# A change to a kernel

A Trainium2 kernel in raw Bass. Each change is traced through the code before it is run; then its result is given, and at the end why.

## The inputs

From the reference program:

~~~python
D_MODEL = 1024
BATCH = 1
SEQ = 256
DEPTH = 1
N_META = 16
D_MIX = 2 * D_MODEL
SSD_HEAD_DIM = 64
SSD_HEADS = 24
D_SSD = SSD_HEADS * SSD_HEAD_DIM
SSD_GROUPS = 4
SSD_STATE = 128
SSD_CONV = 4
SSD_CHUNK = 128
D_XBC = D_SSD + 2 * SSD_GROUPS * SSD_STATE
D_SC = D_MIX - D_SSD
SC_CONV = 3
D_IN = D_SSD + D_XBC + SSD_HEADS + 3 * D_SC
PEER_HEADS = 8
PEER_KEYS = 128
PEER_EXPERTS = PEER_KEYS * PEER_KEYS
PEER_TOPK = 16
PEER_QDIM = 256
PEER_HALF = PEER_QDIM // 2
PEER_BLOCK = 512
EPS = 1e-6
DEPTH_2 = 2
N_A_LAYERS = DEPTH_2 // 2
N_B_LAYERS = DEPTH_2 - N_A_LAYERS
HG_EXPAND = 128
HG_HEADS = D_MODEL // HG_EXPAND
HG_DV = D_MODEL // HG_HEADS
HG_CHUNK = 32
ATT_HEAD_DIM = 64
ATT_Q_HEADS = D_MODEL // ATT_HEAD_DIM
ATT_KV_HEADS = 2
ATT_GROUP = ATT_Q_HEADS // ATT_KV_HEADS
WINDOW = 128
D_FF = 2816
CONV_WIDTH = 3
F32 = jnp.float32
_drawn_inputs = setup_inputs
def setup_inputs(seed=0):
    out = dict(first_inputs(seed))
    for name, value in second_inputs(seed + 1).items():
        if name != "x":
            out[name + "_2"] = value
    return out
def setup_inputs(seed=0):
    import zlib
    import numpy as np
    out = dict(_drawn_inputs(seed))
    spreads = {}
    factors = {'hg_norm_2': 3.036,
     'hg_lb_logits_2': 7.027,
     'hg_out_norm_2': 5.064,
     'kv_norm_2': 8.0,
     'attn_norm_2': 8.0,
     'attn_sinks_2': 83.793,
     'ffn_norm_2': 2.838,
     'ffn_conv_b_2': 4.368,
     'final_norm_2': 22.842}
    for name, (base, spread) in spreads.items():
        noise = np.random.default_rng([zlib.crc32(name.encode()), seed]).standard_normal(out[name].shape)
        drawn = base * np.exp(spread * noise) if base else spread * noise
        out[name] = __import__('jax').numpy.asarray(drawn.astype(out[name].dtype))
    for name, factor in factors.items():
        out[name] = (out[name] * factor).astype(out[name].dtype)
    return out
~~~

## The kernel

This version passes the check below. Parts that the changes do not touch are left out, as marked.

~~~python
from contextlib import ExitStack
import numpy as np
import concourse.bass as bass
from concourse import mybir
F32 = mybir.dt.float32
F32R = mybir.dt.float32r
U32 = mybir.dt.uint32
BF16 = mybir.dt.bfloat16
ACT = mybir.ActivationFunctionType
ALU = mybir.AluOpType
AX = mybir.AxisListType
P = 128
D = 1024
KT = D // P
SEQ = 256
TT = SEQ // P
META = 16
TM = META + SEQ
EPS = 1e-6
# ... lines 20 to 26 left out
PH, TOPK = 8, 16
KEYS = 128
HG_H = 8
# ... lines 30 to 39 left out
N_V = N_U + KEYS
N_HG = N_V + KEYS
N_HGO = N_HG + 32
# ... lines 43 to 47 left out
RING = 4
AHEAD = 3
# ... lines 50 to 59 left out
LEVELS = (64, 32, 16, 8, 4, 2, 1, 0)
TAB_TRIU, TAB_DIST, TAB_LEVEL = 0, P, P + 3 * P
NTAB = TAB_LEVEL + len(LEVELS) * P
class Chain:
    def __init__(self, eng, sem):
        self.eng, self.sem, self.n, self.dyn = eng, sem, 0, 0
# ... lines 66 to 70 left out
    def link(self, ins):
        self.inc(ins)
        self.wait()
def steps(eng, count, unroll, body, chain=None, per=0):
    full = count // unroll
    if full >= 2:
        start = chain.n if chain else 0
        with eng.Fori(0, full) as i:
            for r in range(unroll):
                if chain:
                    chain.dyn = i * (per * unroll)
                    before = chain.n
# ... lines 83 to 93 left out
def build(nc, t):
    ctx = ExitStack()
    with ctx:
# ... lines 97 to 100 left out
        raw = sb("raw", RING * 1024)
# ... lines 102 to 105 left out
        yhi = sb("yhi", 2 * SEQ, F32R)
        ylo = sb("ylo", 2 * SEQ, F32R)
        h = sb("h", TT * D)
        vec = sb("vec", NVEC)
        ident = sb("ident", P)
        iota = sb("iota", P)
        tiny = sb("tiny", 64)
        arena = sb("arena", 32768)
        bank = [ctx.enter_context(nc.psum_tensor(f"bank{i}", [P, 512], F32)) for i in range(8)]
        def V(name, i=0, n=1):
            o = VEC[name][0]
            if isinstance(i, int):
                return vec[:, o + i:o + i + n]
            return vec[:, bass.ds(i + o, n)]
# ... lines 120 to 128 left out
        hi_ready = sem("hi_ready")
        lo_ready = sem("lo_ready")
        slabs_done = sem("slabs_done")
# ... lines 132 to 136 left out
        y_hi = sem("y_hi")
        y_lo = sem("y_lo")
# ... lines 139 to 149 left out
        S = {}
        def s(name):
            if name not in S:
                S[name] = sem(name)
            return S[name]
# ... lines 155 to 157 left out
        def at(n0, i, r, U):
# ... lines 159 to 165 left out
        def load(sp, n0, i, r, U):
            if n0 + r >= RING:
                sp.wait_ge(lo_ready, at(n0, i, r, U) - RING + 1)
# ... lines 169 to 173 left out
        def split_hi(act, n0, i, r, U):
            if isinstance(i, int) and at(n0, i, r, U) >= N_SLABS:
                return
            q = slot(n0, r)
            act.wait_ge(raw_ready[q], (rounds(n0, i, r, U) + 1) * 16)
            act.wait_ge(slabs_done, at(n0, i, r, U) + 1)
            nc.scalar.activation(whi[:, q * 1024:(q + 1) * 1024], raw[:, q * 1024:(q + 1) * 1024],
                                 ACT.Copy).then_inc(hi_ready, 1)
        def split_lo(dve, n0, i, r, U):
            if isinstance(i, int) and at(n0, i, r, U) >= N_SLABS:
                return
            q = slot(n0, r)
            dve.wait_ge(hi_ready, at(n0, i, r, U) + 1)
            nc.vector.tensor_tensor(wlo[:, q * 1024:(q + 1) * 1024], raw[:, q * 1024:(q + 1) * 1024],
                                    whi[:, q * 1024:(q + 1) * 1024].bitcast(F32), ALU.subtract)\
                .then_inc(lo_ready, 1)
        def up(pe, n0, u0, i, r, U, T, t0=0, Tall=SEQ, uU=None, between=None, x_ready=None):
# ... lines 191 to 205 left out
            last.then_inc(slabs_done, 1)
        def up_tokens(pe, n0, u0, i, r, U):
            n, u = at(n0, i, r, U), at(u0, i, r, U)
# ... lines 209 to 211 left out
            for tt in range(TT):
                for k in range(KT):
                    w = slice(q * 1024 + k * P, q * 1024 + (k + 1) * P)
                    x = slice(k * SEQ + tt * P, k * SEQ + (tt + 1) * P)
                    o = bank[b][:, tt * P:(tt + 1) * P]
                    nc.tensor.matmul(o, xhi[:, x], whi[:, w], start=k == 0, stop=False)
# ... lines 218 to 229 stand in the diff
                    nc.tensor.matmul(o, xhi[:, x], wlo[:, w], start=False, stop=False)
                    last = nc.tensor.matmul(o, xlo[:, x], whi[:, w], start=False, stop=k == KT - 1)
            last.then_inc(slabs_done, 1)
        def down_half(o, y, nh, q, first):
            w = slice(q * 1024 + nh * 512, q * 1024 + (nh + 1) * 512)
            nc.tensor.matmul(o, yhi[:, y], whi[:, w], start=first, stop=False, skip_group_check=True)
            nc.tensor.matmul(o, yhi[:, y], wlo[:, w], start=False, stop=False, skip_group_check=True)
            return nc.tensor.matmul(o, ylo[:, y], whi[:, w], start=False, stop=True, skip_group_check=True)
        def down(pe, n0, d0, i, r, U, dU=None, dr=None, first=False):
            dU, dr = (U if dU is None else dU), (r if dr is None else dr)
            n, d = at(n0, i, r, U), at(d0, i, dr, dU)
            q, yq = slot(n0, r), (d0 + dr) % 2
            pe.wait_ge(lo_ready, n + 1)
            pe.wait_ge(y_lo, d + 1)
            for tt in range(TT):
                y = slice(yq * SEQ + tt * P, yq * SEQ + (tt + 1) * P)
                for nh in range(2):
                    last = down_half(bank[4 + 2 * tt + nh][:, :], y, nh, q, first)
            last.then_inc(slabs_done, 1)
        def down_last(pe, n, d):
            for tt in range(TT):
                for z in range(2):
                    q, yq = slot(n + z, 0), (d + z) % 2
                    if tt == 0:
                        pe.wait_ge(lo_ready, n + z + 1)
                        pe.wait_ge(y_lo, d + z + 1)
                    y = slice(yq * SEQ + tt * P, yq * SEQ + (tt + 1) * P)
                    for nh in range(2):
                        last = down_half(bank[4 + 2 * tt + nh][:, :], y, nh, q, False)
                        if z and 2 * tt + nh < 3:
                            last.then_inc(bank_done, 1)
                    if tt:
                        last.then_inc(slabs_done, 1)
# ... lines 263 to 269 left out
        D_V = 16
        D_HGO = D_V + KEYS
# ... lines 272 to 282 left out
        def first_norm_sums(act):
# ... lines 284 to 290 left out
            nc.scalar.activation(RT, MS, ACT.Sqrt).then_inc(rt_done, 1)
        def first_norm_scale(dve):
            dve.wait_ge(ss_done, 3)
            nc.vector.tensor_scalar(MS, SS, 1.0 / D, EPS, ALU.mult, ALU.add).then_inc(ms_done, 1)
            dve.wait_ge(rt_done, 1)
            nc.vector.reciprocal(RS, RT).then_inc(rs_done, 1)
# ... lines 297 to 306 left out
        def first_norm_pe(pe):
            pe.wait_ge(nt_done, 3)
            for j in range(KT):
# ... lines 310 to 312 left out
                for tt in range(TT):
                    last = nc.tensor.transpose(o[:, META + tt * P:META + (tt + 1) * P],
                                               nt[:, tt * D + j * P:tt * D + (j + 1) * P], ident[:, :])
                last.then_inc(tr_done, 1)
        def first_norm_hi(act):
            for j in range(KT):
                act.wait_ge(tr_done, j + 1)
                nc.scalar.activation(xhi[:, j * TM:(j + 1) * TM], bank[j][:, 0:TM], ACT.Copy,
                                     scale=V("g_mix", j)).then_inc(nhi_done, 1)
        def first_norm_lo(dve):
            for j in range(KT):
                x = slice(j * TM, (j + 1) * TM)
                dve.wait_ge(nhi_done, j + 1)
                nc.vector.scalar_tensor_tensor(out=xlo[:, x], in0=bank[j][:, 0:TM], scalar=V("g_mix", j),
                                               in1=xhi[:, x].bitcast(F32), op0=ALU.mult,
# ... lines 328 to 334 stand in the diff
            return a in (T_HG, T_OUT)
        def ss_base(a):
            return 3 * a + (3 if a > T_HG else 0)
        def v_base(a):
# ... lines 339 to 343 left out
        def turn_dve(dve, a, row=None):
            def add(b):
                if b < 3:
                    dve.wait_ge(bank_done, 3 * a + b + 1)
                else:
                    dve.wait_ge(slabs_done, D_END[a] + RING)
                q = slice(b * 512, (b + 1) * 512)
                old = H_OLD if a == T_HG else h
                nc.vector.tensor_tensor(h[:, q], old[:, q], bank[4 + b][:, :], ALU.add).then_inc(h_done, 1)
# ... lines 353 to 362 left out
            if a == T_HG:
                dve.wait_ge(turn_ss, ss_base(a) + 2)
                nc.vector.scalar_tensor_tensor(out=TV[:, 0:1], in0=TSS[:, 0:1], scalar=EPS, in1=TSS[:, 1:2],
                                               op0=ALU.mult, op1=ALU.add).then_inc(turn_v, 1)
# ... lines 367 to 369 left out
            nc.vector.reciprocal(TRS[:, 0:1], TRT[:, 0:1]).then_inc(turn_rs, 1)
# ... lines 371 to 374 left out
            if a == T_HG:
                nc.vector.tensor_tensor(TW, TSS[:, 2:4], TSS[:, 4:6], ALU.add).then_inc(s("turn_w"), 1)
                dve.wait_ge(s("turn_w"), 1)
                nc.vector.scalar_tensor_tensor(out=TV[:, 1:2], in0=TW[:, 0:1], scalar=EPS, in1=TW[:, 1:2],
                                               op0=ALU.mult, op1=ALU.add).then_inc(turn_v, 1)
            else:
                nc.vector.tensor_tensor(TV[:, 1:2], TSS[:, 2:3], TSS[:, 4:5], ALU.add).then_inc(turn_v, 1)
            dve.wait_ge(turn_rt, 2 * a + 2)
            nc.vector.reciprocal(TRS[:, 1:2], TRT[:, 1:2]).then_inc(turn_rs, 1)
# ... lines 384 to 386 left out
        def turn_act(act, a):
# ... lines 388 to 395 left out
            bias = EPS2 if a == T_HG else V("eps")
# ... lines 397 to 404 left out
            nc.scalar.activation(TRT[:, 0:1], TV[:, 0:1] if a == T_HG else TSS[:, 0:1], ACT.Sqrt,
                                 scale=1.0 / D, bias=bias).then_inc(turn_rt, 1)
# ... lines 407 to 417 left out
        TURN_BANK = ((2, 0), (3, 0), (4, 0), (4, 1), (5, 0), (5, 1), (6, 0), (6, 1))
        def turned(j):
            b, half = TURN_BANK[j]
# ... lines 421 to 446 left out
        def turn_lo(dve, a, gain, again=0):
            for j in range(KT):
# ... lines 449 to 451 left out
                nc.vector.scalar_tensor_tensor(out=xlo[:, x], in0=turned(j), scalar=V(gain, j),
                                               in1=xhi[:, x].bitcast(F32), op0=ALU.mult,
                                               op1=ALU.subtract).then_inc(nlo_done, 1)
        def y_act(act, n0, d0, i, r, U, src, prev):
            d = at(d0, i, r, U)
            yq = (d0 + r) % 2
            act.wait_ge(slabs_done, at(n0, i, r, U) - prev + 1 + RING)
            nc.scalar.activation(yhi[:, yq * SEQ:(yq + 1) * SEQ], src, ACT.Copy).then_inc(y_hi, 1)
        def y_dve(dve, d0, i, r, U, src):
            yq = (d0 + r) % 2
            dve.wait_ge(y_hi, at(d0, i, r, U) + 1)
            nc.vector.tensor_tensor(ylo[:, yq * SEQ:(yq + 1) * SEQ], src,
                                    yhi[:, yq * SEQ:(yq + 1) * SEQ].bitcast(F32), ALU.subtract)\
                .then_inc(y_lo, 1)
# ... lines 466 to 494 left out
        assert c.at <= 32768
        CHUNK = (slice(0, META), slice(META, META + P), slice(META + P, TM))
        CW = (META, P, P)
        def xbc(k):
            return XBC[:, k * TM:(k + 1) * TM]
        def dve_setup(dve, chain):
# ... lines 501 to 506 stand in the diff
            up(pe, 0, 0, 0, 0, 4, TM, 0, TM, x_ready=0)
            steps(pe, XBC_T, 4, lambda i, r: up(pe, 1, 1, i, r, 4, TM, 0, TM))
        def sc_slab(m):
# ... lines 510 to 514 left out
        def z_act(act, j):
            act.wait_ge(slabs_done, N_Z + j + 1 + RING)
            if j == 0:
                act.wait_ge(up_evac, N_Z + 2)
            nc.scalar.activation(ZS[:, j * SEQ:(j + 1) * SEQ], bank[(N_Z + j) % 2][:, 0:SEQ], ACT.Silu)\
                .then_inc(up_evac, 1)
        def sc_act(act, m):
            n, j = sc_slab(m), m // 3
            split_hi(act, n + AHEAD, 0, 0, 4)
            if m % 3 == 0:
                act.wait_ge(slabs_done, n + 1 + RING)
# ... lines 526 to 528 left out
                nc.scalar.activation(SCC, bank[n % 2][:, 0:TM], ACT.Copy).then_inc(up_evac, 1)
        def sc_dve(dve, chain, m):
            n, j = sc_slab(m), m // 3
            split_lo(dve, n + AHEAD, 0, 0, 4)
            if m % 3 == 1:
                dve.wait_ge(slabs_done, n + 1 + RING)
# ... lines 535 to 542 left out
                nc.vector.scalar_tensor_tensor(
                    out=CV[:, 0:SEQ], in0=PR[:, META - 2:TM - 2], scalar=V("sc_w", 3 * j),
                    in1=CV[:, 0:SEQ], op0=ALU.mult, op1=ALU.add).then_inc(s("sc_prod"), 1)
            if m % 3 == 2:
                dve.wait_ge(s("sc_prod"), j + 1)
                dve.wait_ge(slabs_done, n + 1 + RING)
                nc.vector.tensor_tensor(Y[:, j * SEQ:(j + 1) * SEQ], CV[:, 0:SEQ],
                                        bank[n % 2][:, META:TM], ALU.mult).then_inc(up_evac, 1)
        def act_in_proj(act, chain):
# ... lines 552 to 560 left out
            def first(n0, i, r):
# ... lines 562 to 565 left out
                nc.scalar.activation(CV[:, b * TM:(b + 1) * TM], bank[b][:, 0:TM], ACT.Identity,
                                     scale=V("conv_w", (n - 1) * 4 + 3), bias=V("conv_b", n - 1))\
# ... lines 568 to 582 left out
        def dve_in_proj(dve, chain):
# ... lines 584 to 593 left out
            def conv(i, r):
# ... lines 595 to 598 left out
                for sh in (1, 2, 3):
                    ins = nc.vector.scalar_tensor_tensor(
# ... lines 601 to 612 left out
        def dve_ssd(dve, chain):
# ... lines 614 to 624 left out
                ins = nc.vector.tensor_tensor_scan(ACS[a, CHUNK[c]], V("one")[a, :].to_broadcast([HEADS, CW[c]]),
                                                   AT[a, CHUNK[c]], 0.0, ALU.mult, ALU.add)
# ... lines 627 to 664 left out
            def decay_differences(k):
                c, g, hh = 1 + k // 8, (k // 2) % 4, k % 2
# ... lines 667 to 684 left out
            for k in range(4 * GROUPS):
                m, hh = k // 2, k % 2
# ... lines 687 to 768 left out
        def pe_ssd(pe):
# ... lines 770 to 778 left out
            nc.tensor.matmul(bank[7][:, 0:HEADS], V("one")[a, :].to_broadcast([HEADS, P]), LDG[a, :],
                             start=True, stop=True).then_inc(s("elb_mm"), 1)
# ... lines 781 to 812 left out
            def half_r(k):
                c, g, hh = 1 + k // 8, (k // 2) % 4, k % 2
# ... lines 815 to 835 left out
            for k in range(4 * GROUPS):
                m, hh = k // 2, k % 2
# ... lines 838 to 930 left out
        def down_act(act, n0, d0, count, src):
            y_act(act, n0, d0, 0, 0, 4, col(src, 0, 0, 4), 2)
            def step(i, r):
                y_act(act, n0 + 1, d0 + 1, i, r, 4, col(src, i, r + 1, 4), 2)
                split_hi(act, n0 + AHEAD, i, r, 4)
            steps(act, count - 1, 4, step)
        def down_dve(dve, n0, d0, count, src):
            y_dve(dve, d0, 0, 0, 4, col(src, 0, 0, 4))
            def step(i, r):
                y_dve(dve, d0 + 1, i, r, 4, col(src, i, r + 1, 4))
                split_lo(dve, n0 + AHEAD, i, r, 4)
            steps(dve, count - 1, 4, step)
        def down_pe(pe, n0, d0, count):
            down(pe, n0, d0, 0, 0, 4, first=True)
            steps(pe, count - 3, 4, lambda i, r: down(pe, n0 + 1, d0 + 1, i, r, 4))
            down_last(pe, n0 + count - 2, d0 + count - 2)
# ... lines 947 to 974 left out
        def dve_wout(dve):
            def normed(k):
                y = YS[:, k * SEQ:(k + 1) * SEQ]
                g = k // GT
                nc.vector.scalar_tensor_tensor(out=y, in0=y, scalar=V("ssd_norm", k),
                                               in1=bank[2 + g // 2][:, (g % 2) * SEQ:(g % 2 + 1) * SEQ],
                                               op0=ALU.mult, op1=ALU.mult).then_inc(s("y_normed"), 1)
# ... lines 982 to 1018 left out
        GATE = c(TT * PH * TOPK)
        GSUM = c(TT * PH)
        G = arena
# ... lines 1022 to 1078 left out
        def act_peer(act, chain):
# ... lines 1080 to 1117 left out
            def g_out(i, r):
                act.wait_ge(s("hot_free"), (i * 4 + r) * TPS + TPS + TPS)
                n = (i * 4 + r) * TPS
                g3 = G[:, :].rearrange("p (k t) -> p t k", t=SEQ)
# ... lines 1122 to 1132 left out
            def y_step(n0, d0, i, r):
                d = at(d0, i, r, 4)
                yq = (d0 + r) % 2
# ... lines 1136 to 1144 left out
        def dve_peer(dve, chain):
# ... lines 1146 to 1149 left out
            def half(tt, hs):
# ... lines 1151 to 1205 left out
            def gates():
                dve.wait_ge(s("gate_e"), 1)
                g3 = GATE.rearrange("p (h k) -> p h k", k=TOPK)
# ... lines 1209 to 1264 left out
            def prod_lo(k0, i, r):
                yq = (D_V + k0 + r) % 2
# ... lines 1267 to 1306 left out
        def sp_peer_loads(sp):
# ... lines 1308 to 1323 left out
            def store(i, r):
                load(sp, N_U + lead, i, r, 4)
                sp.wait_ge(up_evac, at(U_U, i, r, 4) + 1 + 2)
# ... lines 1327 to 1335 left out
            def fetch(k0, i, r):
                q = (k0 + r + 3) % 4
                sp.wait_ge(y_new, at(k0, i, r, 4))
# ... lines 1339 to 1366 left out
        FG, QQ, KK, CUM, VT, GS = (c(HG_H * SEQ) for _ in range(6))
        QK = [c(HG_H * SEQ), c(HG_H * SEQ)]
        PP = c(HG_H * SEQ)
        CR = c(HG_H * P)
        MASK = c(len(LEVELS) * P)
        ONR = c(P)
# ... lines 1373 to 1432 stand in the diff
            split_hi(act, N_HG - 1 + AHEAD, 0, 0, 4)
            nc.scalar.activation(TR1[:, 0:1], TSS[:, 0:1], ACT.Sqrt, scale=1.0 / D, bias=V("eps"))\
                .then_inc(s("x2_rt"), 1)
            nc.scalar.activation(TR1[:, 1:2], TW[:, 0:1], ACT.Sqrt, scale=1.0 / D, bias=V("eps"))\
# ... lines 1437 to 1439 left out
            for j in range(8):
                split_hi(act, N_HG + j + AHEAD, 0, 0, 4)
                act.wait_ge(slabs_done, N_HG + j + 1 + RING)
                nc.scalar.activation(FG[:, j * SEQ:(j + 1) * SEQ], bank[(U_HG + j) % 2][:, 0:SEQ], ACT.Sigmoid)\
                    .then_inc(up_evac, 1)
            for j in range(8):
                split_hi(act, N_HG + 8 + j + AHEAD, 0, 0, 4)
# ... lines 1447 to 1452 stand in the diff
                    act.wait_ge(slabs_done, N_HG + 8 + j + 1 + RING)
                    nc.scalar.activation(QQ[:, j * SEQ:(j + 1) * SEQ], bank[(U_HG + j) % 2][:, 0:SEQ], ACT.Silu)\
# ... lines 1455 to 1497 stand in the diff
            turn_dve(dve, T_HG, G_FINAL)
            turn_lo(dve, T_HG, "hg_norm")
            split_lo(dve, N_HG - 1 + AHEAD, 0, 0, 4)
            l0, l1 = V("lb_logits", 0, 8), V("lb_logits", 8, 8)
            chain.link(nc.vector.tensor_tensor(LBM, l0, l1, ALU.max))
            nc.vector.tensor_tensor(LBE[:, 0:8], l0, LBM, ALU.subtract).then_inc(s("lb_x"), 1)
            nc.vector.tensor_tensor(LBE[:, 8:16], l1, LBM, ALU.subtract).then_inc(s("lb_x"), 1)
            dve.wait_ge(s("lb_e"), 1)
            chain.link(nc.vector.tensor_tensor(LBS, LBE[:, 0:8], LBE[:, 8:16], ALU.add))
            chain.link(nc.vector.reciprocal(LBS, LBS))
            chain.link(nc.vector.tensor_tensor(LB, LBE[:, 0:8], LBS, ALU.mult))
            chain.link(nc.vector.tensor_scalar(LB1, LB, -1.0, 1.0, ALU.mult, ALU.add))
            def forget(j):
# ... lines 1511 to 1515 left out
                nc.vector.tensor_scalar(KK[:, f], FG[:, f], 1.0, -float(P) ** -0.5, ALU.subtract, ALU.mult)\
                    .then_inc(s("keys"), 1)
# ... lines 1518 to 1530 left out
            for j in range(8):
                split_lo(dve, N_HG + 8 + j + AHEAD, 0, 0, 4)
                if j < 4:
                    if j == 0:
                        dve.wait_ge(up_evac, U_HG + 8 + 2)
                    dve.wait_ge(slabs_done, N_HG + 8 + j + 1 + RING)
                    nc.vector.tensor_copy(QQ[:, j * SEQ:(j + 1) * SEQ], bank[(U_HG + j) % 2][:, 0:SEQ])\
                        .then_inc(up_evac, 1)
                if j == 3:
                    dve.wait_ge(s("logf"), 1)
                    for hd in range(HG_H):
# ... lines 1542 to 1566 stand in the diff
                        bank[4 + b][:, :].rearrange("p (c t) -> p c t", t=P)).then_inc(s("level_out"), 1)
# ... lines 1568 to 1635 stand in the diff
        SG = c(2 * SEQ)
        YB = c(2 * SEQ)
        def ffn_steps(f, body, z=0):
            n0, u0, d0 = FFN[f][:3]
# ... lines 1640 to 1657 left out
        def act_ffn(act, f):
# ... lines 1659 to 1663 left out
            def body(n, u, d, i, j, first=False):
# ... lines 1665 to 1667 left out
                act.wait_ge(slabs_done, n + i * 12 + 1 + RING)
                act.wait_ge(silu_done, cb + x + 1)
                nc.scalar.activation(CVF[:, b * SEQ:(b + 1) * SEQ], bank[u % 2][:, 0:SEQ], ACT.Identity,
                                     scale=V(f"fconv_w{f}", x * 3 + 2), bias=V(f"fconv_b{f}", x))\
# ... lines 1672 to 1679 left out
                if first:
                    act.wait_ge(slabs_done, n0)
                else:
                    act.wait_ge(slabs_done, n + i * 12 + RING)
                yq = d % 2
# ... lines 1685 to 1688 left out
        def dve_ffn(dve, f, chain):
# ... lines 1690 to 1694 left out
            def body(n, u, d, i, j, first=False):
# ... lines 1696 to 1699 left out
                for sh in (1, 2):
                    ins = nc.vector.scalar_tensor_tensor(
# ... lines 1702 to 1715 left out
                yq = d % 2
# ... lines 1717 to 1838 left out
        def dve_attn(dve, chain):
# ... lines 1840 to 1869 left out
            def divide(g):
# ... lines 1871 to 1874 left out
                nc.vector.reciprocal(RD[:, b8], RD[:, b8]).then_inc(s("sum_inv"), 1)
# ... lines 1876 to 1908 left out
        def dve_block2(dve, chain):
            dve_hgrn(dve, chain)
            dve_ffn(dve, 0, chain)
            dve_attn(dve, chain)
            dve_ffn(dve, 1, chain)
# ... lines 1914 to 1920 stand in the diff
                normalise(nc.gpsimd, pool, g)
        def sp_block2(sp):
            done = N_V + KEYS + RING + AHEAD
            steps(sp, N_SLABS - done, 4, lambda i, r: load(sp, done, i, r, 4))
        @block.sync
        def _(sp):
# ... lines 1927 to 1929 left out
            sp.dma_start(ident[:, :], t["ident"]).then_inc(vec_in, 16)
            sp.dma_start(iota[:, :], t["iota"]).then_inc(vec_in, 16)
            for n in range(RING):
# ... lines 1933 to 1940 left out
        def _(pe):
            pe.sem_inc(slabs_done, RING)
# ... lines 1943 to 2060 left out
~~~

## The check

Each version is built for the chip and then run in the instruction-level simulator with its race detector on. The run must end, and the outputs must be finite and agree with the reference within bounds. A version can fail by a data race, a semaphore race, a deadlock, NaN or inf, wrong values, a read of memory that it has not written, or a refusal by the build. The simulator fills memory that was never written with NaN and refuses most reads of bytes that still belong to an earlier tile.

## Change 1, to the kernel above

~~~diff
--- before.py
+++ after.py
@@ -218,12 +218,14 @@
                     nc.tensor.matmul(o, xlo[:, x], whi[:, w], start=False, stop=False)
                     last = nc.tensor.matmul(o, xhi[:, x], wlo[:, w], start=False, stop=k == KT - 1)
             last.then_inc(slabs_done, 1)
-        def up_wide(pe, n0, k):
+        def up_wide(pe, n0, k, bank_free=None):
             q = slot(n0 + k, 0)
             pe.wait_ge(lo_ready, n0 + k + 1)
             for tt in range(TT):
                 x = slice(k * SEQ + tt * P, k * SEQ + (tt + 1) * P)
                 for nh in range(2):
+                    if bank_free is not None:
+                        pe.wait_ge(bank_free, 2 * tt + nh + 1)
                     o = bank[2 * tt + nh][:, :]
                     w = slice(q * 1024 + nh * 512, q * 1024 + (nh + 1) * 512)
                     nc.tensor.matmul(o, xhi[:, x], whi[:, w], start=k == 0, stop=False)
@@ -328,7 +330,7 @@
                                                op1=ALU.subtract).then_inc(nlo_done, 1)
         TSS, TW, TV = tiny[:, 32:38], tiny[:, 38:40], tiny[:, 40:42]
         TRT, TRS, TR1 = tiny[:, 42:44], tiny[:, 44:46], tiny[:, 46:48]
-        EPS2 = tiny[:, 48:49]
+        EPS2, LEAST = tiny[:, 48:49], tiny[:, 49:50]
         UT = arena[:, 7 * D + 7 * HG_H * SEQ:7 * D + 8 * HG_H * SEQ]
         JUNK_U = arena[:, 5 * D:7 * D]
         def gained(a):
@@ -501,6 +503,7 @@
             nc.vector.memset(tiny[:, :], 0.0).then_inc(s("setup"), 1)
             dve.wait_ge(s("setup"), 1)
             nc.vector.memset(EPS2, EPS * EPS).then_inc(s("eps2"), 1)
+            nc.vector.memset(LEAST, 1e-37).then_inc(s("eps2"), 1)
         def pe_in_proj(pe):
             first_norm_pe(pe)
             pe.wait_ge(nlo_done, 2)
@@ -1373,60 +1376,92 @@
         LBE = c(16)
         LBM, LBS, LB, LB1 = (c(8) for _ in range(4))
         OSS, OMS, ORT, ORS = (c(16) for _ in range(4))
-        OO, OSQ, OT = QK[0], QK[1], QQ
-        O_ORDER = (0, 2, 1, 3)
+        ONC = c(1)
+        CKN = c(HG_H * SEQ)
+        OO, OSQ = QK[0], QK[1]
+        LEVEL_ORDER = (8, 0, 1, 2, 3, 4, 5, 6, 7)
+        AFTER = {8: (2,), 0: (3, 4), 1: (5,), 2: (6, 7), 3: (8,), 4: (9, 10), 5: (11,), 6: (12, 13), 7: (14, 15)}
+        PLACE_OF = {x: at for at, x in enumerate(LEVEL_ORDER)}
+        def span_of(x):
+            return ((P,) + LEVELS[:-1])[x]
         def pe_hgrn(pe):
             turn_pe(pe, T_HG)
             up(pe, N_HG, U_HG, 0, 0, 4, SEQ, x_ready=lo_base(T_HG))
             steps(pe, 15, 4, lambda i, r: up(pe, N_HG + 1, U_HG + 1, i, r, 4, SEQ))
+            def wide(k):
+                up_wide(pe, N_HG + 16 + k // 8 * 8, k % 8, s("v_out") if k == 8 else None)
             def level(x):
+                before = LEVEL_ORDER[PLACE_OF[x] - 1] if PLACE_OF[x] else None
                 if x < 8:
                     pe.wait_ge(s("qk_q"), x + 1)
-                    pe.wait_ge(s("qk_k"), x + 1)
-                if x:
-                    pe.wait_ge(s("level_out"), 4 * x)
+                    pe.wait_ge(s("e_k"), x + 1)
+                def bank_free(b):
+                    if before is not None:
+                        pe.wait_ge(s("level_out"), 4 * PLACE_OF[x] - 4 + (4 if before == 0 else b + 1))
                 qk = QK[x % 2]
                 if x == 0:
                     for hd in range(HG_H):
+                        if hd % 4 == 0:
+                            bank_free(hd // 4)
                         nc.tensor.matmul(bank[4 + hd // 4][:, (hd % 4) * P:(hd % 4 + 1) * P],
                                          qk[:, hd * SEQ:hd * SEQ + P], qk[:, hd * SEQ + P:(hd + 1) * SEQ],
                                          start=True, stop=True).then_inc(s("level_mm"), 2)
                     return
                 for hc in range(2 * HG_H):
+                    if hc % 4 == 0:
+                        bank_free(hc // 4)
                     q = slice(hc * P, (hc + 1) * P)
                     a, b = (KK[:, q], QQ[:, q]) if x == 8 else (qk[:, q], qk[:, q])
                     nc.tensor.matmul(bank[4 + hc // 4][:, (hc % 4) * P:(hc % 4 + 1) * P], a, b,
                                      start=True, stop=True).then_inc(s("level_mm"), 1)
+            pe.wait_ge(s("onr_in"), 16)
+            nc.tensor.transpose(bank[7][:, 0:P], ONR, ident[:, :]).then_inc(s("onr_tr"), 1)
             pe.wait_ge(up_evac, U_HG + 16 + 2)
-            for k in range(16):
-                if k == 8:
-                    pe.wait_ge(s("v_out"), 4)
-                up_wide(pe, N_HG + 16 + k // 8 * 8, k % 8)
-                if k % 2:
-                    level(k // 2)
-            level(8)
+            wide(0)
+            wide(1)
+            pe.wait_ge(s("q_silu"), 1)
+            pe.wait_ge(s("onc"), 1)
+            for x in LEVEL_ORDER:
+                level(x)
+                for k in AFTER[x]:
+                    wide(k)
             pe.wait_ge(s("level_out"), 4 * 9)
-            for tt in range(TT):
-                for hd in range(HG_H):
-                    o = bank[4 + 2 * tt + hd // 4][:, (hd % 4) * P:(hd % 4 + 1) * P]
-                    v = lambda half: VT[:, half * D + hd * P:half * D + (hd + 1) * P]
-                    if tt == 0:
-                        last = nc.tensor.matmul(o, PP[:, hd * SEQ:hd * SEQ + P], v(0), start=True, stop=True)
-                    else:
-                        nc.tensor.matmul(o, CR[:, hd * P:(hd + 1) * P], v(0), start=True, stop=False)
-                        last = nc.tensor.matmul(o, PP[:, hd * SEQ + P:(hd + 1) * SEQ], v(1), start=False, stop=True)
-                    if hd % 4 == 3:
-                        last.then_inc(s("o_mm"), 1)
+            def read_out(half):
+                for tt in range(TT):
+                    for hd in range(4 * half, 4 * half + 4):
+                        o = bank[4 + 2 * tt + half][:, (hd % 4) * P:(hd % 4 + 1) * P]
+                        v = lambda c: VT[:, c * D + hd * P:c * D + (hd + 1) * P]
+                        if tt == 0:
+                            last = nc.tensor.matmul(o, PP[:, hd * SEQ:hd * SEQ + P], v(0), start=True, stop=True)
+                        else:
+                            nc.tensor.matmul(o, CR[:, hd * P:(hd + 1) * P], v(0), start=True, stop=False)
+                            last = nc.tensor.matmul(o, PP[:, hd * SEQ + P:(hd + 1) * SEQ], v(1),
+                                                    start=False, stop=True)
+                    last.then_inc(s("o_mm"), 1)
+            def turned_out(half):
+                pe.wait_ge(s("o_gated"), 8 * half + 8)
+                for j in range(4):
+                    for tt in range(TT):
+                        c = tt * D + (4 * half + j) * P
+                        last = nc.tensor.transpose(bank[j][:, half * SEQ + tt * P:half * SEQ + (tt + 1) * P],
+                                                   OO[:, c:c + P], ident[:, :])
+                    last.then_inc(s("o_tr"), 1)
+            read_out(0)
+            read_out(1)
             pe.wait_ge(s("g_out"), 4)
-            for x, b in enumerate(O_ORDER):
-                pe.wait_ge(s("o_gated"), x + 1)
-                tt, hh = b // 2, b % 2
-                for j in range(4 * hh, 4 * hh + 4):
-                    last = nc.tensor.transpose(bank[j // 2][:, (j % 2) * SEQ + tt * P:(j % 2) * SEQ + (tt + 1) * P],
-                                               OO[:, tt * D + j * P:tt * D + (j + 1) * P], ident[:, :])
-                    if tt and j % 2:
-                        last.then_inc(s("o_tr"), 1)
-            down_pe(pe, N_HGO, D_HGO, 8)
+            turned_out(0)
+            down(pe, N_HGO, D_HGO, 0, 0, 4, first=True)
+            down(pe, N_HGO + 1, D_HGO + 1, 0, 0, 4)
+            down(pe, N_HGO + 2, D_HGO + 2, 0, 0, 4)
+            pe.wait_ge(y_lo, D_HGO + 4)
+            turned_out(1)
+            for j in (3, 4, 5):
+                down(pe, N_HGO + j, D_HGO + j, 0, 0, 4)
+            down_last(pe, N_HGO + 6, D_HGO + 6)
+        def turned_y(j):
+            return bank[j % 4][:, j // 4 * SEQ:(j // 4 + 1) * SEQ]
+        def halves(ap, half):
+            return ap.rearrange("p (t a h) -> p a t h", t=TT, a=2)[:, half]
         def act_hgrn(act, chain):
             turn_act(act, T_HG)
             turn_hi(act, T_HG, "hg_norm")
@@ -1447,6 +1482,8 @@
                 if j == 1:
                     act.wait_ge(s("keys"), 8)
                     nc.scalar.activation(FG, FG, ACT.Ln).then_inc(s("logf"), 1)
+                if j == 2:
+                    nc.scalar.activation(CKN, KK, ACT.Ln, bias=LEAST).then_inc(s("logk"), 1)
                 if j == 4:
                     act.wait_ge(up_evac, U_HG + 12 + 2)
                 if j >= 4:
@@ -1455,43 +1492,58 @@
                         .then_inc(up_evac, 1)
                 if j == 5:
                     nc.scalar.activation(QQ[:, 0:4 * SEQ], QQ[:, 0:4 * SEQ], ACT.Silu).then_inc(s("q_silu"), 1)
+            def split(k):
+                split_hi(act, N_HG + 16 + k + AHEAD, 0, 0, 4)
             def level_exp(x):
-                m = (P,) + LEVELS[:-1]
-                m = m[x]
-                act.wait_ge(s("dcum"), x + 1)
+                m = span_of(x)
+                act.wait_ge(s("dcum"), 2 * x + 2)
                 e = QK[x % 2].rearrange("p (b w) -> p b w", w=2 * m)
                 nc.scalar.activation(e[:, :, m:2 * m], e[:, :, m:2 * m], ACT.Exp).then_inc(s("e_q"), 1)
                 nc.scalar.activation(e[:, :, 0:m], e[:, :, 0:m], ACT.Exp, scale=-1.0).then_inc(s("e_k"), 1)
-            for k in range(16):
-                if k % 2 == 0:
-                    level_exp(k // 2)
-                split_hi(act, N_HG + 16 + k + AHEAD, 0, 0, 4)
-                if k == 7:
-                    act.wait_ge(slabs_done, N_HG + 16 + 8 + RING)
-                    for b in range(4):
-                        nc.scalar.activation(VT[:, b * 512:(b + 1) * 512], bank[b][:, :], ACT.Copy)\
-                            .then_inc(s("v_out"), 1)
+            level_exp(0)
+            split(0)
+            level_exp(1)
+            for k in (1, 2, 3):
+                split(k)
+            for x in range(2, 8):
+                level_exp(x)
+                for k in AFTER[x - 2]:
+                    split(k + 1)
+                    if k == 7:
+                        act.wait_ge(slabs_done, N_HG + 16 + 8 + RING)
+                        for b in range(4):
+                            nc.scalar.activation(VT[:, b * 512:(b + 1) * 512], bank[b][:, :], ACT.Copy)\
+                                .then_inc(s("v_out"), 1)
+            for k in (12, 13, 14):
+                split(k + 1)
+            nc.scalar.activation(tiny[:, 29:30], V("one"), ACT.Silu)
             act.wait_ge(slabs_done, N_HG + 32 + RING)
-            for b in O_ORDER:
+            for b in (0, 2, 1, 3):
                 nc.scalar.activation(GS[:, b * 512:(b + 1) * 512], bank[b][:, :], ACT.Silu).then_inc(s("g_out"), 1)
+            def squares(half):
+                for tt in range(TT):
+                    b = 2 * tt + half
+                    act.wait_ge(s("o_mm"), 2 * half + tt + 1)
+                    nc.scalar.activation(OSQ[:, b * 512:(b + 1) * 512], bank[4 + b][:, :], ACT.Square)\
+                        .then_inc(s("o_sq"), 1)
+            def roots(half):
+                act.wait_ge(s("o_ms"), half + 1)
+                nc.scalar.activation(halves(ORT, half), halves(OMS, half), ACT.Sqrt).then_inc(s("o_rt"), 1)
+            def y(j):
+                act.wait_ge(s("o_tr"), j + 1)
+                act.wait_ge(slabs_done, N_HGO + j - 2 + 1 + RING)
+                yq = (D_HGO + j) % 2
+                nc.scalar.activation(yhi[:, yq * SEQ:(yq + 1) * SEQ], turned_y(j), ACT.Copy, scale=ONC)\
+                    .then_inc(y_hi, 1)
+            squares(0)
             nc.scalar.activation(tiny[:, 28:29], V("one"), ACT.Sqrt)
-            for b in range(4):
-                act.wait_ge(s("o_mm"), b + 1)
-                nc.scalar.activation(OSQ[:, b * 512:(b + 1) * 512], bank[4 + b][:, :], ACT.Square)\
-                    .then_inc(s("o_sq"), 1)
-            act.wait_ge(s("o_ms"), 1)
-            nc.scalar.activation(ORT, OMS, ACT.Sqrt).then_inc(s("o_rt"), 1)
-            for b in range(4):
-                act.wait_ge(s("o_tr"), b + 1)
-                nc.scalar.activation(OT[:, b * 512:(b + 1) * 512], bank[b][:, :], ACT.Copy).then_inc(s("ot"), 1)
-            act.wait_ge(s("ot"), 4)
-            down_act(act, N_HGO, D_HGO, 8, OT)
-        def k_side(ops, eng, x):
-            m = ((P,) + LEVELS[:-1])[x]
-            eng.wait_ge(s("e_k"), x + 1)
-            e = QK[x % 2].rearrange("p (b w) -> p b w", w=2 * m)
-            k3 = KK.rearrange("p (b w) -> p b w", w=2 * m)
-            ops.tensor_tensor(e[:, :, 0:m], e[:, :, 0:m], k3[:, :, 0:m], ALU.mult).then_inc(s("qk_k"), 1)
+            squares(1)
+            roots(0)
+            roots(1)
+            y(0)
+            for j in range(7):
+                y(j + 1)
+                split_hi(act, N_HGO + j + AHEAD, 0, 0, 4)
         def dve_hgrn(dve, chain):
             dve.wait_ge(s("h_back"), 16)
             dve.wait_ge(s("row_in"), 16)
@@ -1542,25 +1594,29 @@
                         q = slice(hd * SEQ, (hd + 1) * SEQ)
                         nc.vector.tensor_tensor_scan(CUM[:, q], V("one").to_broadcast([P, SEQ]), FG[:, q], 0.0,
                                                      ALU.mult, ALU.add).then_inc(s("cum"), 1)
+            dve.wait_ge(s("onr_tr"), 1)
+            nc.vector.tensor_copy(ONC, bank[7][:, 0:1]).then_inc(s("onc"), 1)
+            def split(k):
+                split_lo(dve, N_HG + 16 + k + AHEAD, 0, 0, 4)
             def q_side(x):
-                m = ((P,) + LEVELS[:-1])[x]
+                m = span_of(x)
                 dve.wait_ge(s("e_q"), x + 1)
                 e = QK[x % 2].rearrange("p (b w) -> p b w", w=2 * m)
                 q3 = QQ.rearrange("p (b w) -> p b w", w=2 * m)
                 nc.vector.tensor_tensor(e[:, :, m:2 * m], e[:, :, m:2 * m], q3[:, :, m:2 * m], ALU.mult)\
                     .then_inc(s("qk_q"), 1)
             def take(x):
+                at = PLACE_OF[x]
                 if x == 0:
                     for b in range(2):
-                        dve.wait_ge(s("level_mm"), 8 * (b + 1))
+                        dve.wait_ge(s("level_mm"), 16 * at + 8 * (b + 1))
                         nc.vector.tensor_copy(CR[:, b * 512:(b + 1) * 512], bank[4 + b][:, :])\
                             .then_inc(s("level_out"), 2)
                     return
-                dve.wait_ge(s("masks"), 16)
                 for b in range(4):
-                    dve.wait_ge(s("level_mm"), 16 * x + 4 * (b + 1))
-                    if x > 1:
-                        dve.wait_ge(s("level_out"), 4 * (x - 1) + b + 1)
+                    dve.wait_ge(s("level_mm"), 16 * at + 4 * (b + 1))
+                    if at:
+                        dve.wait_ge(s("level_out"), 4 * (at - 1) + b + 1)
                     nc.vector.copy_predicated(
                         PP[:, b * 512:(b + 1) * 512].rearrange("p (c t) -> p c t", t=P),
                         MASK[:, (x - 1) * P:x * P].bitcast(U32).unsqueeze(1).to_broadcast([P, 4, P]),
@@ -1568,68 +1624,84 @@
             dve.wait_ge(up_evac, U_HG + 16 + 2)
             dve.wait_ge(s("q_silu"), 1)
             dve.wait_ge(s("scores_zero"), 1)
-            for k in range(16):
-                if k % 2 == 0:
-                    if k:
-                        take(k // 2 - 1)
-                    q_side(k // 2)
-                    if k == 0:
-                        k_side(nc.vector, dve, 0)
-                split_lo(dve, N_HG + 16 + k + AHEAD, 0, 0, 4)
-            take(7)
+            dve.wait_ge(s("masks"), 16)
+            split(0)
+            q_side(0)
+            split(1)
+            split(2)
             take(8)
-            for b in range(4):
-                dve.wait_ge(s("o_sq"), b + 1)
-                nc.vector.tensor_reduce(OSS[:, 4 * b:4 * b + 4],
-                                        OSQ[:, b * 512:(b + 1) * 512].rearrange("p (h d) -> p h d", d=P),
-                                        AX.X, ALU.add).then_inc(s("o_ss"), 1)
-            dve.wait_ge(s("o_ss"), 4)
-            nc.vector.tensor_scalar(OMS, OSS, 1.0 / P, EPS, ALU.mult, ALU.add).then_inc(s("o_ms"), 1)
-            dve.wait_ge(s("o_rt"), 1)
-            chain.link(nc.vector.reciprocal(ORS, ORT))
-            dve.wait_ge(s("gg"), 1)
-            def normed(b):
-                q = slice(b * 512, (b + 1) * 512)
-                nc.vector.tensor_tensor(
-                    OO[:, q].rearrange("p (h d) -> p h d", d=P), bank[4 + b][:, :].rearrange("p (h d) -> p h d", d=P),
-                    ORS[:, 4 * b:4 * b + 4].unsqueeze(2).to_broadcast([P, 4, P]), ALU.mult).then_inc(s("o_norm"), 1)
-            normed(O_ORDER[0])
-            for x, b in enumerate(O_ORDER):
-                if x < 3:
-                    normed(O_ORDER[x + 1])
-                q = slice(b * 512, (b + 1) * 512)
-                dve.wait_ge(s("o_norm"), x + 1)
-                nc.vector.tensor_tensor(OO[:, q], OO[:, q], GS[:, q], ALU.mult).then_inc(s("o_gated"), 1)
-            dve.wait_ge(s("ot"), 4)
-            down_dve(dve, N_HGO, D_HGO, 8, OT)
+            q_side(1)
+            split(3)
+            for x in range(8):
+                take(x)
+                for k in AFTER[x]:
+                    if k < 15:
+                        split(k + 1)
+                if x + 2 < 8:
+                    q_side(x + 2)
+            def sums(half):
+                for tt in range(TT):
+                    b = 2 * tt + half
+                    dve.wait_ge(s("o_sq"), 2 * half + tt + 1)
+                    nc.vector.tensor_reduce(OSS[:, 4 * b:4 * b + 4],
+                                            OSQ[:, b * 512:(b + 1) * 512].rearrange("p (h d) -> p h d", d=P),
+                                            AX.X, ALU.add).then_inc(s("o_ss"), 1)
+                dve.wait_ge(s("o_ss"), 2 * half + 2)
+                nc.vector.tensor_scalar(halves(OMS, half), halves(OSS, half), 1.0 / P, EPS, ALU.mult, ALU.add)\
+                    .then_inc(s("o_ms"), 1)
+            def gated(half):
+                dve.wait_ge(s("o_rt"), half + 1)
+                chain.link(nc.vector.reciprocal(halves(ORS, half), halves(ORT, half)))
+                for tt in range(TT):
+                    b = 2 * tt + half
+                    if half == 0:
+                        dve.wait_ge(s("g_out"), tt + 1)
+                    else:
+                        dve.wait_ge(s("g_out"), 4)
+                    for hd in range(4):
+                        q = slice(b * 512 + hd * P, b * 512 + (hd + 1) * P)
+                        nc.vector.scalar_tensor_tensor(out=OO[:, q], in0=bank[4 + b][:, hd * P:(hd + 1) * P],
+                                                       scalar=ORS[:, 4 * b + hd:4 * b + hd + 1], in1=GS[:, q],
+                                                       op0=ALU.mult, op1=ALU.mult).then_inc(s("o_gated"), 1)
+            def y(j):
+                dve.wait_ge(y_hi, D_HGO + j + 1)
+                yq = (D_HGO + j) % 2
+                nc.vector.scalar_tensor_tensor(out=ylo[:, yq * SEQ:(yq + 1) * SEQ], in0=turned_y(j), scalar=ONC,
+                                               in1=yhi[:, yq * SEQ:(yq + 1) * SEQ].bitcast(F32), op0=ALU.mult,
+                                               op1=ALU.subtract).then_inc(y_lo, 1)
+            sums(0)
+            sums(1)
+            gated(0)
+            gated(1)
+            y(0)
+            for j in range(7):
+                y(j + 1)
+                split_lo(dve, N_HGO + j + AHEAD, 0, 0, 4)
         def pool_hgrn(pool, chain):
             pool.wait_ge(y_new, KEYS)
             pool.dma_start(GROW, t["final_norm"]).then_inc(s("last_row"), 16)
             pool.dma_start(MASK, t["tables"][:, TAB_LEVEL:TAB_LEVEL + len(LEVELS) * P]).then_inc(s("masks"), 16)
             pool.dma_start(ONR, t["hg_out_norm"]).then_inc(s("onr_in"), 16)
             nc.gpsimd.memset(PP, 0.0).then_inc(s("scores_zero"), 1)
-            pool.wait_ge(s("cum"), 8)
-            pool.wait_ge(s("keys"), 8)
+            pool.wait_ge(s("logk"), 1)
+            for hd in range(HG_H):
+                q = slice(hd * SEQ, (hd + 1) * SEQ)
+                pool.wait_ge(s("cum"), hd + 1)
+                nc.gpsimd.tensor_tensor(CKN[:, q], CUM[:, q], CKN[:, q], ALU.subtract).then_inc(s("ckn"), 1)
+            pool.wait_ge(s("ckn"), 8)
             def differences(x):
-                m = ((P,) + LEVELS[:-1])[x]
+                m = span_of(x)
                 if x >= 2:
-                    pool.wait_ge(s("level_mm"), 16 * (x - 1))
+                    pool.wait_ge(s("level_mm"), 16 * (PLACE_OF[x - 2] + 1))
+                e = QK[x % 2].rearrange("p (b w) -> p b w", w=2 * m)
                 c3 = CUM.rearrange("p (b w) -> p b w", w=2 * m)
-                nc.gpsimd.tensor_tensor(QK[x % 2].rearrange("p (b w) -> p b w", w=2 * m), c3,
-                                        c3[:, :, m - 1:m].to_broadcast([P, HG_H * SEQ // (2 * m), 2 * m]),
-                                        ALU.subtract).then_inc(s("dcum"), 1)
-            differences(0)
+                k3 = CKN.rearrange("p (b w) -> p b w", w=2 * m)
+                ref = c3[:, :, m - 1:m].to_broadcast([P, HG_H * SEQ // (2 * m), m])
+                nc.gpsimd.tensor_tensor(e[:, :, m:2 * m], c3[:, :, m:2 * m], ref, ALU.subtract)\
+                    .then_inc(s("dcum"), 1)
+                nc.gpsimd.tensor_tensor(e[:, :, 0:m], k3[:, :, 0:m], ref, ALU.subtract).then_inc(s("dcum"), 1)
             for x in range(8):
-                if x:
-                    pool.wait_ge(s("qk_k"), x)
-                    k_side(nc.gpsimd, pool, x)
-                if x < 7:
-                    differences(x + 1)
-            pool.wait_ge(s("g_out"), 4)
-            pool.wait_ge(s("onr_in"), 16)
-            g3 = GS.rearrange("p (h d) -> p h d", d=P)
-            nc.gpsimd.tensor_tensor(g3, g3, ONR.unsqueeze(1).to_broadcast([P, 2 * HG_H, P]), ALU.mult)\
-                .then_inc(s("gg"), 1)
+                differences(x)
         FFN = ((N_FF0, U_FF0, D_FF0, T_FF0), (N_FF1, U_FF1, D_FF1, T_FF1))
         c = Carve(B0)
         CVF = c(2 * SEQ)
@@ -1914,7 +1986,6 @@
             dve_output(dve)
         def pool_block2(pool, chain):
             pool_hgrn(pool, chain)
-            pool.wait_ge(s("gg"), 1)
             pool.wait_ge(h_done, 4 * T_ATT + 4)
             pool.dma_start(DIST, t["tables"][:, TAB_DIST:TAB_DIST + W3]).then_inc(s("dist_in"), 16)
             for g in range(3):
~~~

### Trace

1. The hunks in order.
- `up_wide` gains `bank_free`, waiting 1..4 for banks 0..3.
- `LEAST` is `tiny[:, 49:50]`, memset with a second `eps2` increment.
- The carve gains `ONC` (1) and `CKN` (2048), and the names `OT` and `O_ORDER` go.
- `pe_hgrn`: `ONR` is transposed into bank 7, level 8 comes first, read-out and turning go by halves, and downs are unrolled.
- `act_hgrn`: `logk`, new split order, squares and roots by half, `y(j)` read from PSUM. `k_side` goes.
- `dve_hgrn`: `onc` copy, new `take` counts, `sums`/`gated`/`y`.
- `pool_hgrn`: `CKN = CUM - CKN`, two `dcum` per level. `gg` goes, with its wait in `pool_block2`.

2. Does `LEAST` break `eps2` or reach Ln unwritten? Both increments come from the Vector queue after the `setup` wait. A wait for 1 is still met by the first memset. ACT reads `LEAST` at j = 2, after `keys` 8, which Vector raises much later. The Trainium skill calls VectorE's queue strict FIFO. Other users of `tiny` are in omitted lines.

3. Is the algebra of the key side right? `KK` is (f-1)(-P^-0.5), so it is 0 or positive when f is at most 1. Ln sees at least 1e-37, giving about -85, finite. `CKN` becomes CUM - lnK; `exp` with scale -1 of `CKN - ref` is K·exp(ref - CUM). For columns 0..m-1, ref - CUM is at most 0, so there is no overflow. The query side has CUM - ref, also at most 0. The extra rounding is likely about half an ulp of CUM - lnK, beside the error of Ln itself.

4. Who orders `CKN`? ACT writes it and raises `logk`. Pool waits for `logk`, then for `cum` hd+1 per head, then `ckn` 8 before `differences`. This covers the cross-core warning for GpSimd. Both operands are in SBUF, which is legal. Space: 9·2048 + 1024 + 1024 + 128 + about 112 + 2049 is about 22.8K elements. B0 is in omitted lines, so the total cannot be formed.

5. Does bank 7 collide? Bank 7 was last read by `turn_dve`'s add, and PE passed `x_ready=lo_base(T_HG)`, raised later on Vector. PE transposes after `onr_in` 16. Vector waits for `onr_tr`, copies, raises `onc`; PE waits for `onc` before level 8 writes banks 4..7. `ONR` has equal rows (it was broadcast over heads), so its transpose holds norm[p] in column 0. After the later transposes partitions are the head dimension, so the scale fits.

6. Level counts. Place 0 is level 8: 16 `level_mm`, and `take(8)` waits 4, 8, 12, 16 and raises `level_out` to 4. Place 1 is level 0: 8 matmuls by 2 reach 32; `take(0)` waits 24, 32 and raises to 6, 8. PE's level 0 waits for 1 and 2 on banks 4 and 5. Level 1 waits for 0+4+4 = 8 on all banks; banks 6 and 7 were freed at 4. Level 2 waits 9..12. `take(1)` waits 5..8, already past `take(8)`'s write to PP; `take(2)` waits 9..12. The last, place 8, ends at 36, which PE awaits as 4*9. Mask index 7 for level 8 is unchanged.

7. Is a `QK` buffer overwritten early? `differences(2)` waits for level_mm 16*(1+1) = 32, the end of level 0. `differences(3)` waits 48, level 1. `differences(7)` waits 16*(6+1) = 112, level 5. PE waits for both `qk_q` and `e_k`, and ACT waits for 2x+2 `dcum`. Both halves are covered.

8. Can the split order deadlock? `split(k)` makes slab k+3 and needs wide k-1.
- Start: slabs 0..2 are ready. Wides 0 and 1 release splits 1 and 2. `take(8)` needs level 8, then split 3 needs wide 2, which follows level 8.
- Middle: level 2 needs `q_side(2)`, which needs `level_exp(2)` and level 0. Vector's splits 4 and 5 need wides 3 and 4, after level 0. Then wides 6, 7 use splits 3, 4.
- ACT's split 8 needs wide 7; then it raises `v_out`, and wide 8 waits for it. Slab 8 came from split 5. Vector reaches split 9 only after `take(3)`, and wide 8 precedes that slab's need.
- End: splits 13, 14, 15 need wides 12, 13, 14; split 15 makes slab 18, equal to `N_HGO + 2`.
No cycle appears.

9. Are the output halves indexed alike? b = 2tt+half, and `halves` picks columns 8t+4half+h, matching `4*b+hd`. `o_mm` counts 1, 2 for banks 4, 6 and 3, 4 for 5, 7; `squares` waits the same. `g_out` order 0, 2, 1, 3 fits waits 1, 2 then 4. ACT reads of banks 4..7 end before `o_rt`, so no collision with `gated`. The 3-D strided sqrt beside the other half's write touches disjoint columns. `scalar_tensor_tensor` has one PSUM tensor, which is legal.

10. Does the first `down` overwrite banks 5 and 7 while `gated(1)` still reads? `turned_out(0)` waits only for `o_gated` 8, so that wait does not cover it. `down` however waits for `y_lo` D_HGO+1, raised by Vector's `y(0)`, queued after `gated(1)`. The strict FIFO closes this.

11. Does `turned_out(1)` write banks 0..3 beside readers of columns 0:256? PE waits for `y_lo` D_HGO+4, so `y(0..3)` is done on Vector, and each followed ACT's `y_hi`. `y(4)` waits for `o_tr` 5. Up to then: `y(3)` needs down 1; split `N_HGO+5` needs slab `N_HGO+1`; down 2 has slab `N_HGO+2` from step 8. No cycle. Later, down 6 needs split `N_HGO+6`, which needs down 2; `y(7)` needs down 5, before `down_last`. `yhi` reuse waits for down j-2.

12. `gg` guarded the deleted multiply; DIST still waits for `h_done`. `ot` guarded the deleted copy. Semaphores: four names go (`qk_k`, `gg`, `o_norm`, `ot`) and four come.

13. Nothing traced fails. The riskiest new access is the first `down` writing banks 5 and 7 after a wait on only half the gates, closed by `pe.wait_ge(y_lo, d + 1)` behind `gated(1)`. The forecast is a pass, with doubt left for omitted users of `tiny` and the carve base.

Verdict before the run: it passes the check (chance of passing: 82 in 100).

### Result

The version passed the check. It also gave the right result on a Trainium2 chip.

## Why change 1 passed

A near version failed with a data race:

~~~text
RaceCondition: Single-core race (core 0)
READ(raw) without proper synchronization with prior op WRITE(raw) that updates raw_ready0 to 1504, but this READ only waited on raw_ready0 >= 1488. The prior op is SDMA packets on HWDGE queue of SP (qSPDynamicHW) engines 0,1,2,3,4,5,6,7,8,9,10,11,12,13,14,15 (#634 on engine 0).
Prior Instruction I-468 :  SP DMACopy out=[dt.float32@raw_set:[[4096, 128], [1, 1024]], R64[SP_bcreg0_lo:SP_bcreg0_hi]] in=[dt.float32@in_stream_set:R[SP_tmp_466][[1024, 128], [1, 1024]], R64[SP_bcreg0_lo:SP_bcreg0_hi]] queue=qSPDynamicHW mode=Copy oob_is_err=True cce_op=AluOpType.bypass single_packet=False ant_dge_precooked=True  update:S[raw_ready0]+=16
[cut]
~~~

From that version to this one:

~~~diff
--- before.py
+++ after.py
@@ -1515,5 +1515,5 @@
                             nc.scalar.activation(VT[:, b * 512:(b + 1) * 512], bank[b][:, :], ACT.Copy)\
                                 .then_inc(s("v_out"), 1)
-            for k in AFTER[6] + AFTER[7]:
+            for k in (12, 13, 14):
                 split(k + 1)
             nc.scalar.activation(tiny[:, 29:30], V("one"), ACT.Silu)
@@ -1544,8 +1544,5 @@
             for j in range(7):
                 y(j + 1)
-                if j:
-                    split_hi(act, N_HGO + j + AHEAD, 0, 0, 4)
-                else:
-                    split_hi(act, N_HGO + AHEAD, 0, 0, 4)
+                split_hi(act, N_HGO + j + AHEAD, 0, 0, 4)
         def dve_hgrn(dve, chain):
             dve.wait_ge(s("h_back"), 16)
@@ -1639,5 +1636,6 @@
                 take(x)
                 for k in AFTER[x]:
-                    split(k + 1)
+                    if k < 15:
+                        split(k + 1)
                 if x + 2 < 8:
                     q_side(x + 2)
~~~

The place that could break most easily is the hand-over of weight slabs from the `split(k)` loops to the output projection. `split(k)` prepares slab `N_HG + 16 + k + AHEAD`, and `N_HGO` is `N_HG + 32`, so k = 15 makes `N_HGO + 2`. The closing loops start at `N_HGO + j + AHEAD`, which is `N_HGO + 3`. Each slab is thus split once: ACT by `for k in (12, 13, 14):`, Vector by `if k < 15:`.

The near version also ran k = 15 from `AFTER[7] = (14, 15)`. `split(16)` made `N_HGO + 3`, and the closing loop made it again, so `hi_ready` and `lo_ready` ran one high. The load into a slot waits `at(n0, i, r, U) - RING + 1` on `lo_ready`. The first split of `N_HGO + 3` lets the load of `N_HGO + 7` go, while the second split still reads that slot of `raw`.

The message fits: 1488 = 93·16 and 1504 = 94·16, a reader of fill 93 beside the DMA of fill 94. It does not name the reader; likely it is this second split. The rule comes from the code: a counter used as a slab number allows one increment per slab.

The trace in hindsight. Step 8 carries the case: it ends the splits at 15 and names "slab 18, equal to `N_HGO + 2`", which recounts correctly. Step 11 traces later splits but never sets `N_HGO + 3` beside it as the next slab, and no step asks whether a slab is split twice or what an extra `lo_ready` would release. Step 13 ranks the bank 5 and 7 overwrite as riskiest; its closure holds, yet the near run broke elsewhere. Step 5's equal rows of `ONR` rest on a layout not printed: broadcasting over heads does not show them. Step 3's rounding estimate is a guess. Steps 2 and 4 left users of `tiny` and the carve base open; the pass in the simulator and on the chip settles both for this version.

To carry over. When a change reschedules ring splits through a table such as `AFTER`, list the slab numbers each engine splits across the boundary to the next phase and check that each appears exactly once, since these semaphores serve as slab numbers that release loads.
